# A change to a kernel

A Trainium2 kernel in raw Bass. Each change is traced through the code before it is run; then its result is given, and at the end why.

## The inputs

From the reference program:

~~~python
D_MODEL = 1024
BATCH = 1
SEQ = 512
DEPTH = 1
HEAD_DIM = 64
N_HEADS = 8
N_KV_HEADS = 2
GROUP = N_HEADS // N_KV_HEADS
WINDOW = 128
BLOCK = 128
ATTN_SCALE = HEAD_DIM ** -0.5
ATTN_WIDTH = N_HEADS * HEAD_DIM
KV_WIDTH = N_KV_HEADS * HEAD_DIM
CONV_GROUPS = 8
CONV_WIDTH = CONV_GROUPS * 64
CONV_K = 3
IN_WIDTH = ATTN_WIDTH + 2 * KV_WIDTH + 3 * CONV_WIDTH + 2 * D_MODEL
D_FF = 2816
FFN_CONV_K = 3
NORM_EPS = 1e-5
DEPTH_2 = 2
CHUNK = 64
MIX_WIDTH = D_MODEL
ATT_HEADS = 8
ATT_HEAD_DIM = 64
ATT_WIDTH = ATT_HEADS * ATT_HEAD_DIM
LEFT_CHUNKS = 8
BAND = (LEFT_CHUNKS + 1) * CHUNK
REL_CLIP = 256
RET_HEADS = 4
RET_HEAD_DIM = 128
RET_WIDTH = RET_HEADS * RET_HEAD_DIM
SPLIT_WIDTHS = (ATT_WIDTH, ATT_WIDTH, ATT_WIDTH, ATT_WIDTH,
                RET_WIDTH, RET_WIDTH, RET_WIDTH, RET_WIDTH)
IN_WIDTH_2 = sum(SPLIT_WIDTHS)
EPS = 1e-6
ROPE_BASE = 10000.0
NEG_INF = -1e30
_drawn_inputs = setup_inputs
def setup_inputs(seed=0):
    out = dict(first_inputs(seed))
    for name, value in second_inputs(seed + 1).items():
        if name != "x":
            out[name + "_2"] = value
    return out
def setup_inputs(seed=0):
    import zlib
    import numpy as np
    out = dict(_drawn_inputs(seed))
    spreads = {}
    factors = {'sinks': 7.599, 'ffn_norm': 2.922, 'rel_bias_2': 8.0, 'final_gain_2': 2.867}
    for name, (base, spread) in spreads.items():
        noise = np.random.default_rng([zlib.crc32(name.encode()), seed]).standard_normal(out[name].shape)
        drawn = base * np.exp(spread * noise) if base else spread * noise
        out[name] = __import__('jax').numpy.asarray(drawn.astype(out[name].dtype))
    for name, factor in factors.items():
        out[name] = (out[name] * factor).astype(out[name].dtype)
    return out
~~~

## The kernel

This version passes the check below. Parts that the changes do not touch are left out, as marked.

~~~python
from contextlib import ExitStack
import numpy as np
import concourse.bass as bass
from concourse import mybir
F32 = mybir.dt.float32
F32R = mybir.dt.float32r
I32 = mybir.dt.int32
ALU = mybir.AluOpType
ACT = mybir.ActivationFunctionType
P = 128
SEQ = 512
NB = SEQ // P
D = 1024
KT = D // P
D_FF = 2816
FT = D_FF // P
BAND = 639
MASKED = -1e30
NO_MAX = -3e38
EPS1, EPS2 = 1e-5, 1e-6
RET_HEADS, RET_DIM = 4, 128
FF_PASSES = FT // 2
IN1, BRANCH, OUT1, UP, DOWN = 0, 34, 42, 50, 94
IN2, OUT2, LAYER_UNITS = 116, 148, 40
UNITS = IN2 + 2 * LAYER_UNITS
LAYERS = 2
IN1_TILES = [0, 1, 2, 3, 4, 5, 6, 7, 10, 11, 14, 15, 8, 9, 12, 13, 16, 17] + list(range(18, 34))
IN2_PANELS = [256 * i for i in list(range(6)) + list(range(8, 14)) + [6, 7, 14, 15]]
DOWN_ORDER = [0, 2, 1, 3, 4, 6, 5, 7]
ATT2 = 22
ATT1 = 20
C_MIX, C_BIN, C_FFN, C_FIN, C_GAIN, C_FGAIN, C_CONV = 0, 8, 42, 50, 58, 74, 82
N_COLS = 94
def emptied(u):
    return u + 1 if u < DOWN else u - IN2 + DOWN + 8 + 1
def shape_constants():
    c = np.arange(SEQ)[None, :]
    p = np.arange(P)[:, None]
    table = np.zeros((P, RET_HEADS * SEQ + 2), np.float32)
    for h in range(RET_HEADS):
# ... lines 41 to 46 left out
    table[:, RET_HEADS * SEQ + 1] = np.where(np.arange(P) < 64, -1.0, 1.0)
    return table
def two_pi_parts(scale):
    rest, parts = 2 * np.pi * scale, []
    for _ in range(5):
        unit = 2.0 ** (np.floor(np.log2(rest)) - 8)
        part = np.floor(rest / unit) * unit
        parts.append(float(part))
        rest -= part
    return parts
def two_blocks_kernel(
    nc, x, mix_norm, w_in, b_in, sinks, conv_w, w_attn_branch, w_conv_branch, w_out, ffn_norm, w_up,
    ffn_conv_w, w_down, final_norm, positions_2, norm_gain_2, w_in_2, w_out_2, rel_bias_2,
    final_gain_2, out,
):
    constants = nc.inline_tensor(shape_constants(), name="shape_constants")
    constants = constants if isinstance(constants, bass.AP) else constants.ap()
    band_rows = nc.dram_tensor("band_rows", (16, BAND + 1), F32, kind="Internal").ap()
    base = (nc.sbuf_base + 63) // 64 * 64
    K = 1024
    placed = [base]
    def keep(name, shape, dt):
        size = int(np.prod(shape[1:])) * 4
        t = nc.alloc_sbuf_tensor_at(name, shape, dt, offset=placed[0])
        placed[0] += (size + 31) // 32 * 32
        return t
    raw = keep("raw", [P, 2, 8, 256], F32)
    w_hi = keep("w_hi", [P, 4, 8, P], F32R)
    w_lo = keep("w_lo", [P, 4, 8, P], F32R)
    h = keep("h", [P, KT, SEQ], F32)
    x_hi = keep("x_hi", [P, KT, SEQ], F32R)
    x_lo = keep("x_lo", [P, KT, SEQ], F32R)
    factor = keep("factor", [P, SEQ], F32)
    diagonal = keep("diagonal", [P, NB, P], F32)
    sum_sq = keep("sum_sq", [P, 2, SEQ], F32)
    squares_at = placed[0]
    squares = keep("squares", [P, 2, SEQ], F32)
    ident = keep("ident", [P, P], F32)
    mean = keep("mean", [P, P], F32)
    cols = keep("cols", [P, N_COLS], F32)
    taps = keep("taps", [P, 132], F32)
    last_taps = keep("last_taps", [P, 1, 2, 2], F32)
    early_taps = keep("early_taps", [P, 2, 2, 2], F32)
    gg = keep("gg", [P, KT], F32)
    sink_cols = keep("sink_cols", [P, 8], F32)
    consts = keep("consts", [P, 2], F32)
    peak = keep("peak", [P, 2, 2], F32)
    neg_peak = keep("neg_peak", [P, 2, 2], F32)
    total = keep("total", [P, 2, 2], F32)
    sink_exp = keep("sink_exp", [P, 2, 2], F32)
    share = keep("share", [P, 2, 2], F32)
    r_tok = keep("r_tok", [P, 2, NB], F32)
    ones = keep("ones", [P, P], F32)
    region = placed[0]
    def at(name, shape, dt, kb):
        size = int(np.prod(shape[1:])) * 4
        end = region + int(kb * K) + size
        assert end <= 229344, (name, end - 229344)
        return nc.alloc_sbuf_tensor_at(name, shape, dt, offset=region + int(kb * K))
    x_rows = at("x_rows", [P, NB, D], F32, 0)
    vec_rows = at("vec_rows", [N_COLS, P], F32, 16)
    tap_rows = at("tap_rows", [66, 2, P], F32, 17)
    bias_rows = at("bias_rows", [16, 513], F32, 18)
    band = at("band", [16, BAND + 1], F32, 21)
    gates = at("gates", [P, 16, SEQ], F32, 0)
    attn_hi = at("attn_hi", [P, 4, SEQ], F32R, 32)
    attn_lo = at("attn_lo", [P, 4, SEQ], F32R, 40)
    cb = at("cb", [P, 2, SEQ], F32, 32)
    cc = at("cc", [P, 2, SEQ], F32, 36)
    cx = at("cx", [P, 2, SEQ], F32, 40)
    conv_f = at("conv_f", [P, SEQ], F32, 44)
    conv_in = at("conv_in", [P, SEQ + 2], F32, 84)
    conv_hi = at("conv_hi", [P, 4, SEQ], F32R, 48)
    conv_lo = at("conv_lo", [P, 4, SEQ], F32R, 56)
# ... lines 121 to 154 left out
    angle = at("angle", [P, SEQ], F32, 88)
    turns_i = nc.alloc_sbuf_tensor_at("turns_i", [P, SEQ], I32, offset=squares_at)
    turns_f = nc.alloc_sbuf_tensor_at("turns_f", [P, SEQ], F32, offset=squares_at + 4 * SEQ)
    out_rows = at("out_rows", [P, NB, D], F32, 28)
    scaled = at("scaled", [P, 2, SEQ], F32, 44)
    main = [nc.alloc_psum_tensor(f"main{i}", [P, SEQ], F32) for i in range(4)]
    aux = [nc.alloc_psum_tensor(f"aux{i}", [P, SEQ], F32) for i in range(4)]
    def soft1(i, half, n):
        return (soft1_pair[:, i % 3, half, 0:n] if i % 3 < 2 else squares[:, 0, half * 256:half * 256 + n])
    def soft2(i, half, n):
        return soft2_pair[:, i % 3, half, 0:n] if i % 3 < 2 else squares[:, half, 0:n]
    def sem(name):
        return nc.alloc_semaphore(name)
# ... lines 168 to 194 left out
    diagonal_ready = sem("diagonal_ready")
    factor_spread = sem("factor_spread")
# ... lines 197 to 237 left out
    ret_diagonal = sem("ret_diagonal")
    ret_spread = sem("ret_spread")
# ... lines 240 to 253 left out
    class Steps:
        def __init__(self, engine, semaphore):
            self.engine, self.semaphore, self.n = engine, semaphore, 0
            self.counts = {}
        def then(self, instruction):
            self.n += 1
            instruction.then_inc(self.semaphore, 1)
        def settle(self):
            self.engine.wait_ge(self.semaphore, self.counts.get(self.n, self.n))
        def enter_pass(self, passes_before, per_pass):
            self.first = self.n
            self.counts = {self.n + j: self.engine.snap(passes_before * per_pass + (self.n + j))
                           for j in range(1, per_pass + 1)}
        def leave_loop(self, passes):
            self.n, self.counts = self.first + passes * (self.n - self.first), {}
    def snapped(engine, values):
        return [v if isinstance(v, int) else engine.snap(v) for v in values]
    def pass_taps(j, i):
        return taps[:].rearrange("p (j g i c) -> p j g i c", j=3, g=2, c=2)[:, j, :, bass.ds(i, 1), :]\
            .rearrange("p j g i c -> p j g (i c)")
    def tile_rows(w, k0, kn, c0, cn):
        return w[k0 * P:(k0 + kn) * P, c0:c0 + cn].rearrange("(k p) c -> p k c", p=P)
    def first_slot(u):
        return 2 * (u - ATT1)
    def att_step(i):
        return i // NB, i % NB
# ... lines 280 to 282 left out
    def _(sp):
        def panel(n, first, second):
            if n >= 2:
                sp.wait_ge(lo_ready, 2 * n - 2)
            load(n % 2, first, second)
        def load(slot, first, second):
            sp.dma_start(raw[:, slot, 0:4, :], first).then_inc(raw_loaded[slot], 16)
            sp.dma_start(raw[:, slot, 4:8, :], second).then_inc(raw_loaded[slot], 16)
        def projection(n, w, c0):
            panel(n, tile_rows(w, 0, 4, c0, 256), tile_rows(w, 4, 4, c0, 256))
        def x_chunk(c):
            sp.dma_start(x_rows[:, :, 256 * c:256 * c + 256],
                         x[0, :, 256 * c:256 * c + 256].rearrange("(b p) d -> p b d", p=P))\
                .then_inc(x_loaded[c], 16)
# ... lines 297 to 335 left out
        for i in range(11):
# ... lines 337 to 343 left out
            for j in range(2):
                dst = raw[:, n % 2, 4 * j:4 * j + 4, :].rearrange("p (k c) n -> p k (c n)", c=2)
                src = pair[j].rearrange("p k c n -> p k (c n)")
                sp.dma_start(dst, src).then_inc(raw_loaded[n % 2], 16)
        for layer in range(LAYERS):
            n0 = (IN2 + LAYER_UNITS * layer) // 2
            for i in range(16):
# ... lines 351 to 358 left out
    def _(pe):
        def products(u, bank, rows, right_hi, right_lo, first, last, waits=None):
            for j, r in enumerate(rows):
                if waits:
                    waits(j)
                hi, lo = w_hi[:, u % 4, r, :], w_lo[:, u % 4, r, :]
                pe.matmul(bank, hi, right_hi[j], start=first and j == 0, stop=False)
                pe.matmul(bank, hi, right_lo[j], start=False, stop=False)
                done = pe.matmul(bank, lo, right_hi[j], start=False, stop=last and j == len(rows) - 1)
            return done
        def operands_wait(u):
            pe.wait_ge(lo_ready, u + 1)
            if u >= 4:
                pe.wait_ge(bank_empty, emptied(u - 4))
        def project(u, phase, order=tuple(range(KT)), middle=None, hi=x_hi, lo=x_lo, ready=x_ready,
                    wait=False):
            operands_wait(u)
            bank = main[u % 4][:]
            def tile_wait(j):
                if wait:
                    pe.wait_ge(ready, KT * phase + j + 1)
            for part in range(2):
                some = order[4 * part:4 * part + 4]
                done = products(u, bank, some, [hi[:, k, :] for k in some], [lo[:, k, :] for k in some],
                                part == 0, part == 1, lambda j, part=part: tile_wait(4 * part + j))
                if part == 0 and middle:
                    middle()
            done.then_inc(unit_done, 1)
        def sum_tokens(column, squared):
            for b in range(NB):
                done = pe.matmul(aux[3][:, column + b:column + b + 1], squared[:, b * P:(b + 1) * P],
                                 mean[:, 0:1], start=True, stop=True)
            return done
        def sum_norm(count, norms=1):
            pe.wait_ge(sq_added, count)
            if norms == 2:
                pe.wait_ge(final_added, KT)
            for which in range(norms):
                done = sum_tokens(NB * which, sum_sq[:, which, :])
            done.then_inc(norm_summed, 1)
        def spread_factor(index):
            pe.wait_ge(diagonal_ready, index + 1)
            if index == 3:
                pe.wait_ge(factor_ready, 3)
            pe.matmul(aux[3][:], ones[:], diagonal[:].rearrange("p b s -> p (b s)"),
                      start=True, stop=True).then_inc(factor_spread, 1)
        def turn_v(source, index, bank):
            for b in range(NB):
                done = pe.transpose(bank[:, b * P:(b + 1) * P], source[:, b * P:(b + 1) * P], ident[:])
            done.then_inc(v_turned, 1)
        def mix(i, step, blocks, value, turned):
            pe.wait_ge(turned_ready, 2 * i + 2)
            if i >= 1:
                pe.wait_ge(mixed_read, i)
            for half in range(2):
                for j, kb in enumerate(blocks):
                    done = pe.matmul(aux[3][:, half * P:(half + 1) * P], value(kb),
                                     turned[:, half, j * P:(j + 1) * P],
                                     start=j == 0, stop=j == len(blocks) - 1)
            done.then_inc(mixed, 1)
        def turn(i, half, n, soft):
            pe.wait_ge(probs_ready, 2 * i + half + 1)
            if 2 * i + half >= 1:
                pe.wait_ge(turned_ready, 2 * i + half)
            for j in range(n):
                done = pe.transpose(aux[2][:, j * P:(j + 1) * P],
                                    soft(i, half, n * P)[:, j * P:(j + 1) * P], ident[:])
            done.then_inc(probs_turned, 1)
        def score(i, query, key, n):
            for half in range(2):
                if i >= 1:
                    pe.wait_ge(peaked, 2 * i - 1 + half)
                rows = slice(64 * half, 64 * half + 64)
                pe.matmul(aux[half][:, 0:n * P], query[rows], key[rows], start=True, stop=True)\
                    .then_inc(scored, 1)
        def attention_slot(s, first, blocks, query, key, value, soft, turned):
            if 3 <= s < 19:
                mix(first + s - 3, s - 3, blocks(s - 3), value(s - 3), turned)
            if 2 <= s < 18:
                turn(first + s - 2, 0, len(blocks(s - 2)), soft)
            if s < 16:
                score(first + s, query(s), key(s), len(blocks(s)))
            if 2 <= s < 18:
                turn(first + s - 2, 1, len(blocks(s - 2)), soft)
        pe.wait_ge(ident_ready, 1)
        pe.wait_ge(mix_loaded, 16)
        pe.transpose(aux[3][:, 0:KT], vec_rows[0:KT, :], ident[0:KT, 0:KT]).then_inc(vec_turned, 1)
        def turn_x(k):
            pe.wait_ge(x_loaded[k // 2], 16)
            if k == 3:
                pe.wait_ge(cols_ready, 1)
            if k >= 4:
                pe.wait_ge(h_ready, k - 3)
            for b in range(NB):
                done = pe.transpose(aux[k % 4][:, b * P:(b + 1) * P], x_rows[:, b, k * P:(k + 1) * P],
                                    ident[:])
            done.then_inc(x_turned, 1)
        turn_x(0)
        turn_x(1)
        for k in range(KT):
            if k + 2 < KT:
                turn_x(k + 2)
            if k == 6:
                pe.wait_ge(vec_loaded, 16 * 8)
                pe.wait_ge(h_ready, 5)
                pe.transpose(aux[0][:, 0:N_COLS], vec_rows[:], ident[0:N_COLS, 0:N_COLS])
                for a in range(2):
                    done = pe.transpose(aux[0][:, 128 + 66 * a:194 + 66 * a], tap_rows[:, a, :],
                                        ident[0:66, 0:66])
                done.then_inc(vec_turned, 1)
            pe.wait_ge(x_ready, k + 1)
# ... lines 470 to 479 left out
        def slot1(s):
            attention_slot(s, 0, blocks1, query1, key1, value1, soft1, turned1)
# ... lines 482 to 494 left out
        for u in range(BRANCH, OUT1):
# ... lines 496 to 500 left out
            products(u, main[u % 4][:], range(4), [attn_hi[:, k, :] for k in range(4)],
                     [attn_lo[:, k, :] for k in range(4)], True, True)
            products(u, aux[u % 4][:], range(4, 8), [conv_hi[:, k, :] for k in range(4)],
                     [conv_lo[:, k, :] for k in range(4)], True, True).then_inc(unit_done, 1)
        for u in range(OUT1, UP):
            project(u, 0, hi=merged_hi, lo=merged_lo, ready=merged_ready, wait=u == OUT1)
        for u in range(UP, UP + 4):
            project(u, 1, wait=u == UP)
# ... lines 509 to 512 left out
        with pe.Fori(1, FF_PASSES) as i:
            weights = snapped(pe, [4 * i + UP + part + 1 for part in range(4)])
            banks = snapped(pe, [4 * i + UP + part - 3 for part in range(4)])
            for part in range(4):
# ... lines 517 to 519 left out
                products(u, main[u % 4][:], range(KT), [x_hi[:, k, :] for k in range(KT)],
                         [x_lo[:, k, :] for k in range(KT)], True, True).then_inc(unit_done, 1)
        for u in range(DOWN, IN2):
            panel, c = divmod(u - DOWN, 2)
# ... lines 524 to 539 left out
        for layer in range(LAYERS):
            u0 = IN2 + LAYER_UNITS * layer
            def slot2(s, layer=layer):
                attention_slot(s, 16 + 16 * layer, blocks2, query2, key2, value2, soft2, turned2)
            def ret_mix(r, layer=layer):
                n = 16 * layer + r
                head, j = divmod(r, NB)
                pe.wait_ge(ret_decayed, n + 1)
                if j == 0:
                    if n:
                        pe.wait_ge(ret_read, 4 * layer + head)
                    pe.wait_ge(v_ready, 1 + 8 * layer + 4 + head + 1)
                pe.matmul(aux[2][:, j * P:SEQ], rv[:, j, head * P:(head + 1) * P],
                          decayed[:, r % 2, 0:SEQ - j * P], start=j == 0, stop=j == NB - 1,
                          skip_group_check=True).then_inc(ret_mixed, 1)
            def ret_slot(r, layer=layer):
                n = 16 * layer + r
                if 1 <= r <= 16:
                    ret_mix(r - 1)
                if r >= 6 and (r - 6) % 4 == 0:
                    head = (r - 6) // 4
                    pe.wait_ge(ret_squared, 4 * layer + head + 1)
                    if head:
                        pe.wait_ge(ret_normed, 4 * layer + head)
                    sum_tokens(0, squares[:, head % 2, :]).then_inc(ret_summed, 1)
                if r >= 8 and (r - 8) % 4 == 0:
                    pe.wait_ge(ret_diagonal, 4 * layer + (r - 8) // 4 + 1)
                    pe.matmul(aux[3][:], ones[:], diagonal[:].rearrange("p b s -> p (b s)"),
                              start=True, stop=True).then_inc(ret_spread, 1)
                if r < 16:
                    head, j = divmod(r, NB)
                    if n >= 2:
                        pe.wait_ge(ret_decayed, n - 1)
                    if j == 0:
                        pe.wait_ge(rotated, 8 * layer + 4 + head + 1)
                    pe.matmul(aux[r % 2][:, 0:SEQ - j * P], rk[:, head, j * P:(j + 1) * P],
                              rq[:, head, j * P:SEQ], start=True, stop=True).then_inc(ret_scored, 1)
            for i in range(32):
                u = u0 + i
                def slot(s, i=i, layer=layer):
                    if s % 2 == 0 and 9 <= s // 2 <= 12 or s % 2 == 0 and 21 <= s // 2 <= 24:
                        t = s // 2 - 9 if s // 2 <= 12 else s // 2 - 21 + 4
                        pe.wait_ge(bank_empty, emptied(u0 + s // 2 - 1))
                        if t == 4:
                            pe.wait_ge(mixed_read, 16 * (layer + 2))
                        if t != 0:
                            pe.wait_ge(v_ready, 1 + 8 * layer + t)
                        turn_v(v2_raw[:, (s // 2 - 1) % 2, :], t, aux[3])
                    if ATT2 <= s < ATT2 + 19:
                        if s == ATT2 + 3:
# ... lines 590 to 596 left out
                def middle(i=i, layer=layer):
                    slot(2 * i)
                    if i == 1:
                        sum_norm((3 + layer) * KT, 2 - layer)
                    if i == 2:
                        spread_factor(2 + 2 * layer)
# ... lines 603 to 606 left out
            for i in range(8):
                project(u0 + 32 + i, layer, hi=y_hi, lo=y_lo, ready=y_ready, wait=i == 0)
                if layer == LAYERS - 1 and i >= 1:
                    turn_out = i - 1
                    pe.wait_ge(scaled_ready, turn_out + 1)
                    if turn_out >= 2:
                        pe.wait_ge(out_copied, turn_out - 1)
                    for b in range(NB):
                        done = pe.transpose(aux[turn_out % 2][:, b * P:(b + 1) * P],
                                            scaled[:, turn_out % 2, b * P:(b + 1) * P], ident[:])
                    done.then_inc(out_turned, 1)
        pe.wait_ge(scaled_ready, KT)
        pe.wait_ge(out_copied, KT - 2)
        for b in range(NB):
            done = pe.transpose(aux[1][:, b * P:(b + 1) * P], scaled[:, 1, b * P:(b + 1) * P], ident[:])
        done.then_inc(out_turned, 1)
        sum_norm(5 * KT)
    @block.scalar
    def _(act):
        steps = Steps(act, scalar_step)
        act.dma_start(vec_rows[C_MIX:C_BIN, :], mix_norm[0].rearrange("(t p) -> t p", p=P)).then_inc(mix_loaded, 16)
        for c in (1, 3):
            act.dma_start(x_rows[:, :, 256 * c:256 * c + 256],
                          x[0, :, 256 * c:256 * c + 256].rearrange("(b p) d -> p b d", p=P))\
                .then_inc(x_loaded[c], 16)
        def split(u, loaded=None, done=None):
            if u >= UNITS:
                return
            n = u // 2
            act.wait_ge(raw_loaded[n % 2], 32 * (n // 2 + 1) if loaded is None else loaded)
            if u >= 4:
                act.wait_ge(unit_done, u - 3 if done is None else done)
            act.activation(w_hi[:, u % 4, :, :], raw[:, n % 2, :, (u % 2) * P:(u % 2 + 1) * P],
                           ACT.Copy).then_inc(hi_ready, 1)
        def input_tile(n, k, gain, two=False):
            act.activation(x_hi[:, k, :], h[:, k, :], ACT.Copy, scale=gain).then_inc(x_hi_ready, 1)
            square(n, k, two)
        def square(n, k, two=False):
            last_use = n if two or n % KT == 0 else n - 1
            if last_use >= 1:
                act.wait_ge(sq_added, last_use)
            if two:
                if n > 2 * KT:
                    act.wait_ge(final_added, n - 2 * KT)
                act.activation(squares[:, 1, :], h[:, k, :], ACT.Square,
                               scale=cols[:, C_FIN + k:C_FIN + k + 1])
            act.activation(squares[:, 0 if two else n % 2, :], h[:, k, :], ACT.Square)\
                .then_inc(sq_ready, 1)
        def norm_root(index, norms):
            act.wait_ge(norm_inverted, index + 1)
            act.activation(r_tok[:, 0:norms, :], r_tok[:, 0:norms, :], ACT.Sqrt).then_inc(root_ready, 1)
        def spread(index, target):
            act.wait_ge(factor_spread, index + 1)
            act.activation(target[:], aux[3][:], ACT.Copy).then_inc(factor_ready, 1)
        def exps(i, n, soft, sink=None):
            for half in range(2):
                act.wait_ge(peak_ready, 2 * i + half + 1)
                negative = neg_peak[:, i % 2, half:half + 1]
                if sink is not None:
                    head = sink + half
                    act.activation(sink_exp[:, i % 2, half:half + 1], sink_cols[:, head:head + 1],
                                   ACT.Exp, bias=negative)
                block = soft(i, half, n * P)
                act.activation(block, block, ACT.Exp, bias=negative,
                               accum_out=total[:, i % 2, half:half + 1]).then_inc(exp_ready, 1)
        def copy_turned(i, half, n, turned):
            act.wait_ge(probs_turned, 2 * i + half + 1)
            if i >= 1:
                act.wait_ge(mixed, i)
            act.activation(turned[:, half, 0:n * P], aux[2][:, 0:n * P], ACT.Copy)\
                .then_inc(turned_ready, 1)
        def attention_slot(s, first, blocks, soft, turned, sink):
            if 2 <= s < 18:
                copy_turned(first + s - 2, 0, blocks(s - 2), turned)
            if s < 16:
                exps(first + s, blocks(s), soft, sink(s))
            if 2 <= s < 18:
                copy_turned(first + s - 2, 1, blocks(s - 2), turned)
# ... lines 685 to 699 left out
        def slot1(s):
            attention_slot(s, 0, blocks1, soft1, turned1, lambda s: 2 * (s // NB))
        def attn_round(t):
            act.wait_ge(mixed_read, 4 * t + 4)
            act.activation(attn_hi[:, t, :], q1[:, t, :], ACT.Copy).then_inc(attn_hi_ready, 1)
# ... lines 705 to 740 left out
        def open_gates(m):
            act.wait_ge(bank_empty, 18 + 8 + m + 1)
            for g in range(2):
                tile = 8 * g + m
                done = act.activation(gates[:, tile, :], gates[:, tile, :], ACT.Sigmoid,
                                      bias=cols[:, C_BIN + 18 + tile:C_BIN + 19 + tile])
            done.then_inc(gate_ready, 1)
# ... lines 748 to 763 left out
        def finish_gate(part, count):
            target = gate_y[:, part, :]
            act.wait_ge(up_made, count)
            act.activation(target, target, ACT.Silu).then_inc(silu_ready, 1)
        def finish_value(part, k, count):
            act.wait_ge(g_made, count)
            act.activation(g_hi[:, bass.ds(k, 1), :].rearrange("p k s -> p (k s)"), val_y[:, part, :],
                           ACT.Copy).then_inc(g_hi_ready, 1)
# ... lines 772 to 809 left out
        for u in range(DOWN, IN2):
# ... lines 811 to 818 left out
            if panel in (5, 10):
                n0 = (0 if panel == 5 else 4) + 2 * c
                for n in (n0, n0 + 1):
                    k = DOWN_ORDER[n]
                    act.wait_ge(bank_empty, DOWN + n + 1)
                    act.activation(x_hi[:, k, :], h[:, k, :], ACT.Copy, scale=gg[:, k:k + 1])\
                        .then_inc(x_hi_ready, 1)
                if u >= IN2 - 2:
                    split(u + 4)
                for n in (n0, n0 + 1):
                    square(2 * KT + n, DOWN_ORDER[n], True)
        blocks2 = lambda s: s % NB + 1
        for layer in range(LAYERS):
            u0 = IN2 + LAYER_UNITS * layer
            def slot2(s, layer=layer):
                attention_slot(s, 16 + 16 * layer, blocks2, soft2, turned2, lambda s: None)
            def ret_norm(head, layer=layer):
                act.wait_ge(ret_read, 4 * layer + head + 1)
                act.activation(squares[:, head % 2, :], rq[:, head, :], ACT.Square)\
                    .then_inc(ret_squared, 1)
            def ret_root(head, layer=layer):
                act.wait_ge(ret_inverted, 4 * layer + head + 1)
                act.activation(r_tok[:, 0, :], r_tok[:, 0, :], ACT.Sqrt).then_inc(ret_root_ready, 1)
            def slot(s, layer=layer):
                if ATT2 <= s < ATT2 + 19:
                    slot2(s - ATT2)
                r = s - 43
                if 4 <= r <= 16 and r % 4 == 0:
                    ret_norm(r // 4 - 1)
                if r >= 7 and (r - 7) % 4 == 0:
                    ret_root((r - 7) // 4)
# ... lines 850 to 872 left out
                        .then_inc(swap_ready, 1)
                slot(2 * i + 1)
                act.wait_ge(unit_done, u + 1)
                split(u + 4)
                if i == 0:
                    norm_root(2 + layer, 2 - layer)
                    spread(2 + 2 * layer, factor)
                    if layer == 0:
                        spread(3, swapped)
                if i >= 24:
                    n = 8 * layer + i - 24
                    act.wait_ge(bank_empty, emptied(u))
                    act.activation(gate2[:, u % 4, :], gate2[:, u % 4, :], ACT.Silu)\
                        .then_inc(silu_ready, 1)
                if i >= 25:
                    t = i - 25
                    act.wait_ge(y_made, 8 * layer + t + 1)
                    act.activation(y_hi[:, t, :], gate2[:, (u - 1) % 4, :], ACT.Copy)\
                        .then_inc(y_hi_ready, 1)
            act.wait_ge(y_made, 8 * layer + 8)
            act.activation(y_hi[:, 7, :], gate2[:, (u0 + 31) % 4, :], ACT.Copy).then_inc(y_hi_ready, 1)
            for i in range(8):
                u = u0 + 32 + i
                act.wait_ge(unit_done, u + 1)
                split(u + 4)
                act.wait_ge(bank_empty, emptied(u))
                n = (3 + layer) * KT + i
                if layer < LAYERS - 1:
                    input_tile(n, i, cols[:, C_GAIN + KT + i:C_GAIN + KT + i + 1])
                else:
                    square(n, i)
                    if i >= 1:
                        act.wait_ge(out_turned, i)
                        act.activation(out_rows[:, :, (i - 1) * P:i * P],
                                       aux[(i - 1) % 2][:].rearrange("p (b d) -> p b d", b=NB), ACT.Copy)\
                            .then_inc(out_copied, 1)
        act.wait_ge(out_turned, KT)
        act.activation(out_rows[:, :, (KT - 1) * P:], aux[1][:].rearrange("p (b d) -> p b d", b=NB),
                       ACT.Copy).then_inc(out_copied, 1)
        norm_root(4, 1)
    @block.vector
    def _(dve):
        steps = Steps(dve, vector_step)
        def split(u, rounded=None, done=None):
            if u >= UNITS:
                return
            n = u // 2
            dve.wait_ge(hi_ready, u + 1 if rounded is None else rounded)
            if u >= 4:
                dve.wait_ge(unit_done, u - 3 if done is None else done)
            dve.tensor_tensor(w_lo[:, u % 4, :, :], raw[:, n % 2, :, (u % 2) * P:(u % 2 + 1) * P],
                              w_hi[:, u % 4, :, :].bitcast(F32), ALU.subtract).then_inc(lo_ready, 1)
        def input_rest(n, k, gain):
            dve.wait_ge(x_hi_ready, n + 1)
            dve.scalar_tensor_tensor(x_lo[:, k, :], h[:, k, :], gain, x_hi[:, k, :].bitcast(F32),
                                     ALU.mult, ALU.subtract).then_inc(x_ready, 1)
        def invert_norm(index, eps, two=False):
            dve.wait_ge(norm_summed, index + 1)
            steps.then(dve.tensor_scalar(r_tok[:, 0, :], aux[3][:, 0:NB], eps, None, ALU.add))
            steps.settle()
            if two:
                steps.then(dve.scalar_tensor_tensor(r_tok[:, 1, :], r_tok[:, 0, :], EPS2,
                                                    aux[3][:, NB:2 * NB], ALU.mult, ALU.add))
                steps.settle()
            norms = slice(0, 2 if two else 1)
            dve.reciprocal(r_tok[:, norms, :], r_tok[:, norms, :]).then_inc(norm_inverted, 1)
        def make_diagonal(which):
            for b in range(NB):
                done = dve.tensor_scalar(diagonal[:, b, :], ident[:], r_tok[:, which, b:b + 1], None,
                                         ALU.mult)
            done.then_inc(diagonal_ready, 1)
        def apply_factor(u, target, scale=None):
            if scale is None:
                dve.tensor_tensor(target, main[u % 4][:], factor[:], ALU.mult).then_inc(bank_empty, 1)
            else:
                dve.scalar_tensor_tensor(target, main[u % 4][:], scale, factor[:], ALU.mult, ALU.mult)\
                    .then_inc(bank_empty, 1)
        def soften(i, n, table, scale, start, soft):
            for half in range(2):
                dve.wait_ge(scored, 2 * i + half + 1)
                if i >= 3:
                    dve.wait_ge(probs_turned, 2 * (i - 3) + half + 1)
                dve.tensor_tensor_reduce(
                    soft(i, half, n * P), aux[half][:, 0:n * P], table(half), scale,
                    start(half), ALU.add, ALU.max, peak[:, i % 2, half:half + 1]).then_inc(peaked, 1)
            for half in range(2):
                dve.wait_ge(peaked, 2 * i + half + 1)
                dve.tensor_scalar(neg_peak[:, i % 2, half:half + 1], peak[:, i % 2, half:half + 1],
                                  -1.0, None, ALU.mult).then_inc(peak_ready, 1)
        def read_mixed(i, t, b, target):
            dve.wait_ge(mixed, i + 1)
            for half in range(2):
                rows = slice(64 * half, 64 * half + 64)
                done = dve.tensor_copy(target[rows, t, b * P:(b + 1) * P],
                                       aux[3][rows, half * P:(half + 1) * P])
            done.then_inc(mixed_read, 1)
        def normalise(i, n, soft, with_sink):
            for half in range(2):
                dve.wait_ge(exp_ready, 2 * i + half + 1)
            if with_sink:
                steps.then(dve.tensor_tensor(total[:, i % 2, :], total[:, i % 2, :],
                                             sink_exp[:, i % 2, :], ALU.add))
                steps.settle()
            steps.then(dve.reciprocal(share[:, i % 2, :], total[:, i % 2, :]))
            steps.settle()
            for half in range(2):
                block = soft(i, half, n * P)
                dve.tensor_scalar(block, block, share[:, i % 2, half:half + 1], None, ALU.mult)\
                    .then_inc(probs_ready, 1)
        dve.wait_ge(vec_turned, 1)
# ... lines 983 to 1001 left out
        steps.then(dve.tensor_copy(taps[:], aux[0][:, 128:260]))
        steps.settle()
        dve.tensor_tensor(gg[:], cols[:, C_FIN:C_FIN + KT], cols[:, C_GAIN:C_GAIN + KT], ALU.mult)\
            .then_inc(cols_ready, 1)
        invert_norm(0, EPS1)
        dve.wait_ge(root_ready, 1)
        make_diagonal(0)
        dve.wait_ge(bias_loaded, 16)
        dve.tensor_copy(band[:, 0:383], bias_rows[:, 129:512])
        dve.tensor_copy(band[:, 383:BAND], bias_rows[:, 512:513].to_broadcast((16, 256)))
        dve.memset(band[:, BAND:BAND + 1], 0.0).then_inc(band_ready, 1)
        def slot1(s):
            if s < 16:
                n = min(s % NB + 1, 2)
                table = window[:, 256 - n * P:256]
                soften(s, n, lambda half: table, 0.125,
                       lambda half: sink_cols[:, 2 * (s // NB) + half:2 * (s // NB) + half + 1], soft1)
            if 1 <= s < 17:
                normalise(s - 1, min((s - 1) % NB + 1, 2), soft1, True)
            if 3 <= s < 19:
                read_mixed(s - 3, (s - 3) // NB, (s - 3) % NB, q1)
        def attn_rest(t):
            dve.wait_ge(attn_hi_ready, t + 1)
            dve.tensor_tensor(attn_lo[:, t, :], q1[:, t, :], attn_hi[:, t, :].bitcast(F32),
                              ALU.subtract).then_inc(attn_ready, 1)
        def convolve(t, slot):
            bias_b = cols[:, C_BIN + 6 + t:C_BIN + 7 + t]
# ... lines 1029 to 1048 left out
            dve.tensor_tensor(conv_lo[:, t, :], conv_f[:], conv_hi[:, t, :].bitcast(F32),
                              ALU.subtract).then_inc(conv_ready, 1)
        dve.wait_ge(factor_ready, 1)
        for u in range(IN1, BRANCH):
# ... lines 1053 to 1067 left out
        def merged_rest(m):
            dve.wait_ge(merge_made, m + 1)
            dve.wait_ge(merged_hi_ready, m + 1)
            dve.tensor_tensor(merged_lo[:, m, :], gates[:, m, :], merged_hi[:, m, :].bitcast(F32),
                              ALU.subtract).then_inc(merged_ready, 1)
        for u in range(BRANCH, OUT1):
            m = u - BRANCH
# ... lines 1075 to 1087 left out
        def add_residual(u, k, bank):
            dve.tensor_tensor(h[:, k, :], bank, h[:, k, :], ALU.add).then_inc(bank_empty, 1)
# ... lines 1090 to 1115 left out
        def gated_rest(part, k, count):
            dve.wait_ge(g_made, count)
            dve.wait_ge(g_hi_ready, count)
            tile = [t[:, bass.ds(k, 1), :].rearrange("p k s -> p (k s)") for t in (g_lo, g_hi)]
            dve.tensor_tensor(tile[0], val_y[:, part % 2, :], tile[1].bitcast(F32), ALU.subtract)\
                .then_inc(g_ready, 1)
# ... lines 1122 to 1155 left out
        def take_turns(coarse):
            steps.settle()
            steps.then(dve.tensor_scalar(turns_f[:], angle[:], 1.0 / (2 * np.pi * coarse), None, ALU.mult))
            steps.settle()
            steps.then(dve.tensor_copy(turns_i[:], turns_f[:]))
            steps.settle()
            steps.then(dve.tensor_copy(turns_f[:], turns_i[:]))
            for part in two_pi_parts(coarse):
                steps.settle()
                steps.then(dve.scalar_tensor_tensor(angle[:], turns_f[:], -part, angle[:],
                                                    ALU.mult, ALU.add))
        def rotary_step(step):
# ... lines 1168 to 1175 left out
            else:
                steps.settle()
                steps.then(dve.tensor_scalar(angle[:], angle[:], float(np.float32(3.1415925)),
                                             float(np.float32(-3.1415925)), ALU.min, ALU.max))
                steps.settle()
                dve.tensor_scalar(sin_t[:], angle[:], consts[:, 1:2], None, ALU.mult)\
                    .then_inc(angle_ready, 1)
                steps.then(dve.tensor_scalar(turns_f[:], angle[:], -1.0, None, ALU.mult))
                steps.settle()
                steps.then(dve.tensor_tensor(turns_f[:], turns_f[:], angle[:], ALU.max))
                steps.settle()
                dve.tensor_scalar(cos_t[:], turns_f[:], -1.0, float(np.float32(np.pi / 2)),
                                  ALU.mult, ALU.add).then_inc(angle_ready, 1)
# ... lines 1189 to 1215 left out
        for layer in range(LAYERS):
            u0 = IN2 + LAYER_UNITS * layer
            def slot2(s, layer=layer):
                i = 16 + 16 * layer + s
                t, b = divmod(s, NB)
                if s < 16:
                    soften(i, b + 1, lambda half: rel[:, 2 * t + half, (b + 1) * P - 1::-1], 1.0,
                           lambda half: NO_MAX, soft2)
                if 1 <= s < 17:
                    normalise(i - 1, (s - 1) % NB + 1, soft2, False)
                if 3 <= s < 19:
                    read_mixed(i - 3, (s - 3) // NB, (s - 3) % NB, q2)
            def ret_slot(r, layer=layer):
                n = 16 * layer + r
                if r < 16:
                    head, j = divmod(r, NB)
                    dve.wait_ge(ret_scored, n + 1)
                    if r >= 2:
                        dve.wait_ge(ret_mixed, n - 1)
                    width = SEQ - j * P
                    dve.tensor_tensor(decayed[:, r % 2, 0:width], aux[r % 2][:, 0:width],
                                      decay[:, head, 0:width], ALU.mult).then_inc(ret_decayed, 1)
                if r >= 4 and r % 4 == 0 and r <= 16:
                    head = r // 4 - 1
                    dve.wait_ge(ret_mixed, 16 * layer + r)
                    dve.tensor_copy(rq[:, head, :], aux[2][:]).then_inc(ret_read, 1)
                if r >= 6 and (r - 6) % 4 == 0:
                    head = (r - 6) // 4
                    dve.wait_ge(ret_summed, 4 * layer + head + 1)
                    steps.then(dve.tensor_scalar(r_tok[:, 0, :], aux[3][:, 0:NB], 8.0, EPS2,
                                                 ALU.mult, ALU.add))
                    steps.settle()
                    dve.reciprocal(r_tok[:, 0, :], r_tok[:, 0, :]).then_inc(ret_inverted, 1)
                if r >= 7 and (r - 7) % 4 == 0:
                    head = (r - 7) // 4
                    dve.wait_ge(ret_root_ready, 4 * layer + head + 1)
                    for b in range(NB):
                        done = dve.tensor_scalar(diagonal[:, b, :], ident[:], r_tok[:, 0, b:b + 1], None,
                                                 ALU.mult)
                    done.then_inc(ret_diagonal, 1)
                if r >= 8 and (r - 8) % 4 == 0:
                    head = (r - 8) // 4
                    dve.wait_ge(ret_spread, 4 * layer + head + 1)
                    dve.tensor_tensor(rq[:, head, :], aux[3][:], rq[:, head, :], ALU.mult)\
                        .then_inc(ret_normed, 1)
            def slot(s):
                if ATT2 <= s < ATT2 + 19:
                    if s == ATT2:
                        dve.wait_ge(masked, layer + 1)
                    slot2(s - ATT2)
                if s >= 43:
                    if s == 43 and layer == 0:
                        dve.wait_ge(decay_loaded, 16)
                    ret_slot(s - 43)
            def rotate_straight(n):
                dve.wait_ge(swap_ready, n + 1)
                dve.tensor_tensor(straight[:], straight[:], cos_t[:], ALU.mult)\
                    .then_inc(straight_ready, 1)
            def gate_tile(t, u, layer=layer):
                dve.wait_ge(silu_ready, 2 * 11 + 8 * layer + t + 1)
                source = q2[:, t, :] if t < 4 else rq[:, t - 4, :]
                if t >= 4:
                    dve.wait_ge(ret_normed, 4 * layer + t - 3)
                dve.tensor_tensor(gate2[:, u % 4, :], gate2[:, u % 4, :], source, ALU.mult)\
                    .then_inc(y_made, 1)
            def gate_rest(t, u, layer=layer):
                dve.wait_ge(y_hi_ready, 8 * layer + t + 1)
                dve.tensor_tensor(y_lo[:, t, :], gate2[:, u % 4, :], y_hi[:, t, :].bitcast(F32),
                                  ALU.subtract).then_inc(y_ready, 1)
            for i in range(32):
                u = u0 + i
# ... lines 1287 to 1291 left out
                if i == 0:
                    split(u + 4)
                    invert_norm(2 + layer, EPS2 if layer else EPS1, two=layer == 0)
                    dve.wait_ge(root_ready, 3 + layer)
                    make_diagonal(1 - layer)
                    dve.wait_ge(factor_ready, 3 + 2 * layer)
                    if layer == 0:
                        make_diagonal(0)
                        dve.wait_ge(factor_ready, 4)
                if i < 4:
# ... lines 1302 to 1335 left out
            for i in range(8):
# ... lines 1337 to 1339 left out
                add_residual(u, i, main[u % 4][:])
                if layer < LAYERS - 1:
                    if i >= 1:
                        input_rest(3 * KT + i - 1, i - 1, cols[:, C_GAIN + KT + i - 1:C_GAIN + KT + i])
                else:
                    dve.wait_ge(bank_empty, emptied(u))
                    if i >= 2:
                        dve.wait_ge(out_turned, i - 1)
                    dve.tensor_scalar(scaled[:, i % 2, :], h[:, i, :], cols[:, C_FGAIN + i:C_FGAIN + i + 1],
                                      None, ALU.mult).then_inc(scaled_ready, 1)
            if layer < LAYERS - 1:
                dve.wait_ge(bank_empty, emptied(u0 + 39))
                input_rest(3 * KT + 7, 7, cols[:, C_GAIN + KT + 7:C_GAIN + KT + 8])
        invert_norm(4, EPS2)
        dve.wait_ge(root_ready, 5)
        dve.wait_ge(out_copied, KT)
        for b in range(NB):
            dve.tensor_scalar(out_rows[:, b, :], out_rows[:, b, :], r_tok[:, 0, b:b + 1], None, ALU.mult)\
                .then_inc(out_ready, 1)
    @block.gpsimd
    def _(pool):
        steps = Steps(pool, pool_step)
        steps.then(pool.memset(ident[:], 0.0))
        steps.then(pool.memset(mean[:], 1.0 / D))
        steps.then(pool.memset(ones[:], 1.0))
        steps.then(pool.memset(window[:], 0.0))
        steps.settle()
        pool.affine_select(out=ident[:], in_=ident[:], compare_op=ALU.not_equal, fill=1.0, base=0,
                           pattern=[[-1, P]], channel_multiplier=1).then_inc(ident_ready, 1)
        steps.then(pool.affine_select(out=window[:], in_=window[:], compare_op=ALU.is_gt, fill=MASKED,
                                      base=0, pattern=[[1, 256]], channel_multiplier=-1))
        steps.settle()
        steps.then(pool.affine_select(out=window[:], in_=window[:], compare_op=ALU.is_ge, fill=MASKED,
                                      base=P, pattern=[[-1, 256]], channel_multiplier=1))
        steps.settle()
        pool.memset(conv_in[:, 0:2], 0.0).then_inc(ident_ready, 1)
        def gather(n0, norms_read, buffers=2):
            for k in range(KT):
                tile = squares[:, k % buffers, :]
                pool.wait_ge(sq_ready, n0 + k + 1)
                if k == 0:
                    if norms_read:
                        pool.wait_ge(norm_summed, norms_read)
                    pool.tensor_copy(sum_sq[:, 0, :], tile).then_inc(sq_added, 1)
                else:
                    pool.wait_ge(sq_added, n0 + k)
                    pool.tensor_tensor(sum_sq[:, 0, :], sum_sq[:, 0, :], tile, ALU.add)\
                        .then_inc(sq_added, 1)
        gather(0, 0)
        gather(KT, 1)
        pool.wait_ge(merged_ready, KT)
        pool.wait_ge(unit_done, UP)
        pool.memset(up_in[:, :, 0:2], 0.0).then_inc(ident_ready, 1)
        gather(2 * KT, 2, buffers=1)
        for layer in range(LAYERS):
            pool.wait_ge(rel_loaded, 16 * (layer + 1))
            pool.memset(rel[0:64, :, 0:64], MASKED).then_inc(masked, 1)
            for n in range(8 * layer, 8 * layer + 8):
                pool.wait_ge(swap_ready, n + 1)
                if n == 0:
                    pool.wait_ge(rotary_ready, 2)
                steps.then(pool.tensor_tensor(swapped[:], swapped[:], sin_t[:], ALU.mult))
                steps.settle()
                pool.wait_ge(straight_ready, n + 1)
                target = (rq if n % 8 < 4 else rk)[:, n % 4, :]
                pool.tensor_tensor(target, straight[:], swapped[:], ALU.add).then_inc(rotated, 1)
            gather((3 + layer) * KT, 3 + layer)
    block_cm.__exit__(None, None, None)
_INS = ["x", "mix_norm", "w_in", "b_in", "sinks", "conv_w", "w_attn_branch", "w_conv_branch", "w_out",
        "ffn_norm", "w_up", "ffn_conv_w", "w_down", "final_norm", "positions_2", "norm_gain_2",
        "w_in_2", "w_out_2", "rel_bias_2", "final_gain_2"]
_OUT = ((1, 512, 1024), "float32")
def kernel(**inputs):
# ... lines 1413 to 1415 left out
    from concourse.bass_utils import run_bass_kernel_spmd as _run
    nc = _bacc.Bacc("TRN2", target_bir_lowering=False, num_devices=1)
    arrays, args = {}, []
    for name in _INS:
        a = _np.ascontiguousarray(inputs[name])
        arrays[f"in_{name}_dram"] = a
        args.append(nc.dram_tensor(f"in_{name}_dram", a.shape, _mybir.dt.from_np(a.dtype),
                                   kind="ExternalInput").ap())
    shape, dtype = _OUT
    args.append(nc.dram_tensor("out_dram", shape, _mybir.dt.from_np(_np.dtype(dtype)),
                               kind="ExternalOutput").ap())
    two_blocks_kernel(nc, *args)
    r = _run(nc, [arrays], core_ids=[0])
    return r.results[0]["out_dram"]
~~~

## The check

Each version is built for the chip and then run in the instruction-level simulator with its race detector on. The run must end, and the outputs must be finite and agree with the reference within bounds. A version can fail by a data race, a semaphore race, a deadlock, NaN or inf, wrong values, a read of memory that it has not written, or a refusal by the build. The simulator fills memory that was never written with NaN and refuses most reads of bytes that still belong to an earlier tile. The race detector takes semaphore waits and drains, with what follows from them, as order. Queue order serves between TensorE's matmuls and transposes, except in the row-tile case below; on another engine it does not order a compute instruction's write after an earlier compute instruction's read, whatever the distance. It also counts as data races, when nothing orders them, two engines on one PSUM bank and 32-partition quadrant, reads included; two matmuls from different row tiles of one tiling mode into one bank and quadrant; and two Pool instructions in which different Q7 cores both read or both write the same 16 partitions, the cores being counted from each operand's start partition. A wait on an engine's compute instruction covers its earlier compute instructions. Most reads of SBUF or PSUM bytes last written under another tensor's name are refused, padding included.

## Change 1, to the kernel above

~~~diff
--- before.py
+++ after.py
@@ -77,8 +77,10 @@
     x_hi = keep("x_hi", [P, KT, SEQ], F32R)
     x_lo = keep("x_lo", [P, KT, SEQ], F32R)
     factor = keep("factor", [P, SEQ], F32)
-    diagonal = keep("diagonal", [P, NB, P], F32)
+    diag_hi = keep("diag_hi", [P, NB, P], F32R)
+    sum_sq_at = placed[0]
     sum_sq = keep("sum_sq", [P, 2, SEQ], F32)
+    diag_lo = nc.alloc_sbuf_tensor_at("diag_lo", [P, NB, P], F32R, offset=sum_sq_at + 4 * SEQ)
     squares_at = placed[0]
     squares = keep("squares", [P, 2, SEQ], F32)
     ident = keep("ident", [P, P], F32)
@@ -96,7 +98,7 @@
     sink_exp = keep("sink_exp", [P, 2, 2], F32)
     share = keep("share", [P, 2, 2], F32)
     r_tok = keep("r_tok", [P, 2, NB], F32)
-    ones = keep("ones", [P, P], F32)
+    ones = keep("ones", [P, P], F32R)
     region = placed[0]
     def at(name, shape, dt, kb):
         size = int(np.prod(shape[1:])) * 4
@@ -396,12 +398,16 @@
             for which in range(norms):
                 done = sum_tokens(NB * which, sum_sq[:, which, :])
             done.then_inc(norm_summed, 1)
+        def spread_diagonal():
+            pe.matmul(aux[3][:], ones[:], diag_hi[:].rearrange("p b s -> p (b s)"),
+                      start=True, stop=False)
+            return pe.matmul(aux[3][:], ones[:], diag_lo[:].rearrange("p b s -> p (b s)"),
+                             start=False, stop=True)
         def spread_factor(index):
             pe.wait_ge(diagonal_ready, index + 1)
             if index == 3:
                 pe.wait_ge(factor_ready, 3)
-            pe.matmul(aux[3][:], ones[:], diagonal[:].rearrange("p b s -> p (b s)"),
-                      start=True, stop=True).then_inc(factor_spread, 1)
+            spread_diagonal().then_inc(factor_spread, 1)
         def turn_v(source, index, bank):
             for b in range(NB):
                 done = pe.transpose(bank[:, b * P:(b + 1) * P], source[:, b * P:(b + 1) * P], ident[:])
@@ -564,8 +570,7 @@
                     sum_tokens(0, squares[:, head % 2, :]).then_inc(ret_summed, 1)
                 if r >= 8 and (r - 8) % 4 == 0:
                     pe.wait_ge(ret_diagonal, 4 * layer + (r - 8) // 4 + 1)
-                    pe.matmul(aux[3][:], ones[:], diagonal[:].rearrange("p b s -> p (b s)"),
-                              start=True, stop=True).then_inc(ret_spread, 1)
+                    spread_diagonal().then_inc(ret_spread, 1)
                 if r < 16:
                     head, j = divmod(r, NB)
                     if n >= 2:
@@ -891,6 +896,8 @@
                         .then_inc(y_hi_ready, 1)
             act.wait_ge(y_made, 8 * layer + 8)
             act.activation(y_hi[:, 7, :], gate2[:, (u0 + 31) % 4, :], ACT.Copy).then_inc(y_hi_ready, 1)
+            if layer == LAYERS - 1:
+                act.activation(neg_peak[:, 0, 0:1], neg_peak[:, 0, 0:1], ACT.Sqrt, scale=0.0)
             for i in range(8):
                 u = u0 + 32 + i
                 act.wait_ge(unit_done, u + 1)
@@ -936,11 +943,15 @@
                 steps.settle()
             norms = slice(0, 2 if two else 1)
             dve.reciprocal(r_tok[:, norms, :], r_tok[:, norms, :]).then_inc(norm_inverted, 1)
-        def make_diagonal(which):
+        def make_diagonal(which, ready=diagonal_ready):
             for b in range(NB):
-                done = dve.tensor_scalar(diagonal[:, b, :], ident[:], r_tok[:, which, b:b + 1], None,
-                                         ALU.mult)
-            done.then_inc(diagonal_ready, 1)
+                steps.then(dve.tensor_scalar(diag_hi[:, b, :], ident[:], r_tok[:, which, b:b + 1], None,
+                                             ALU.mult))
+            steps.settle()
+            for b in range(NB):
+                done = dve.scalar_tensor_tensor(diag_lo[:, b, :], ident[:], r_tok[:, which, b:b + 1],
+                                                diag_hi[:, b, :].bitcast(F32), ALU.mult, ALU.subtract)
+            done.then_inc(ready, 1)
         def apply_factor(u, target, scale=None):
             if scale is None:
                 dve.tensor_tensor(target, main[u % 4][:], factor[:], ALU.mult).then_inc(bank_empty, 1)
@@ -1249,10 +1260,7 @@
                 if r >= 7 and (r - 7) % 4 == 0:
                     head = (r - 7) // 4
                     dve.wait_ge(ret_root_ready, 4 * layer + head + 1)
-                    for b in range(NB):
-                        done = dve.tensor_scalar(diagonal[:, b, :], ident[:], r_tok[:, 0, b:b + 1], None,
-                                                 ALU.mult)
-                    done.then_inc(ret_diagonal, 1)
+                    make_diagonal(0, ret_diagonal)
                 if r >= 8 and (r - 8) % 4 == 0:
                     head = (r - 8) // 4
                     dve.wait_ge(ret_spread, 4 * layer + head + 1)
@@ -1361,7 +1369,7 @@
         steps = Steps(pool, pool_step)
         steps.then(pool.memset(ident[:], 0.0))
         steps.then(pool.memset(mean[:], 1.0 / D))
-        steps.then(pool.memset(ones[:], 1.0))
+        steps.then(pool.memset(ones[:].bitcast(F32), 1.0))
         steps.then(pool.memset(window[:], 0.0))
         steps.settle()
         pool.affine_select(out=ident[:], in_=ident[:], compare_op=ALU.not_equal, fill=1.0, base=0,
~~~

### Trace

1. Hunks in order.
 - Allocation: `diagonal` becomes `diag_hi` (F32R, 2048 bytes per partition). `diag_lo` (F32R) is laid at `sum_sq_at + 4 * SEQ`, inside `sum_sq`.
 - `ones` becomes F32R, same size.
 - PE: `spread_diagonal` issues two matmuls into `aux[3]`; `spread_factor` uses it.
 - PE: `ret_slot` uses it with `ret_spread`.
 - ACT: one in-place Sqrt on `neg_peak[:, 0, 0:1]`, last layer only.
 - DVE: `make_diagonal(which, ready)` writes `diag_hi` under `vector_step`, settles, then writes `diag_lo`.
 - DVE: `ret_slot` calls `make_diagonal(0, ret_diagonal)`.
 - Pool: the memset of `ones` goes through an F32 bitcast.

2. Bytes. `sum_sq` is 2 * 512 * 4 = 4096 bytes per partition. `diag_lo` starts 2048 bytes in and holds 4 * 128 * 4 = 2048 bytes, so it is exactly `sum_sq[:, 1, :]`. It does not reach `sum_sq[:, 0, :]` or `squares`. `placed[0]` advances as before, so `region` and everything behind it stay put. Space is unchanged.

3. Who uses `sum_sq[:, 1, :]` under its own name? In the printed code Pool's `gather` writes only `sum_sq[:, 0, :]`. PE reads index 1 only in `sum_norm(..., norms=2)`, reached by `sum_norm((3 + layer) * KT, 2 - layer)` at layer 0. The other calls there, layer 1 and `sum_norm(5 * KT)`, use one norm. The writer that increments `final_added` is in left-out lines; its input is `squares[:, 1, :]`, which ACT writes in `square(..., two=True)` during the DOWN panels.

4. Question: can that writer hit `diag_lo` while the second spread (index 1) is still read by PE? ACT's `spread(1, ...)` waits `factor_spread >= 2`, which the second of the two matmuls raises. ACT issues the two-norm squares later, and they raise `sq_ready`. Any consumer of those squares must follow ACT, hence follows PE's read. The index 1 calls themselves are not printed, but the count is forced: index 2 at layer 0 needs `diagonal_ready >= 3`, with index 0 printed and one in between. That ordering holds whether the hidden writer is DVE or Pool.

5. Question: is `sum_sq[:, 1, :]` read under its name after bytes last written as `diag_lo`? The diagonals at indices 0 and 1 leave `diag_lo` data there. Before the change those bytes had never been written when the final sum began, and an add that reads such unwritten bytes here would fail the check, so the first of the KT additions must overwrite rather than accumulate. PE waits `final_added` to reach KT = 8, so the whole tile is by then under the name `sum_sq`.

6. Other direction at layer 0, i = 0. PE reads index 1 and raises `norm_summed` to 3 on the last sum. DVE's `invert_norm(2, ..., two=True)` waits `norm_summed >= 3`, then `make_diagonal(1)` writes `diag_lo`. The write follows the read and also the earlier writer, through `final_added`. PE next reads `diag_lo` under its last writer's name. Layer 1's gather writes index 0 only, so it cannot disturb `diag_lo` during retention either.

7. `make_diagonal` by hand, with step count n. Four `tensor_scalar` writes take it to n + 4; `steps.settle()` waits for n + 4 on a semaphore only DVE increments through `steps`. Four subtracts then read `diag_hi`. This wait gives the race detector its order for the read-after-write on VectorE, where, by the Trainium skill, the DRAIN after each op alone does not make a same-engine read safe. Unsettled earlier steps are included in n, so the wait cannot be met early. Inside the `Fori` the counts are snapped per pass; the printed calls lie outside it, and `leave_loop` restores n, so later counts include the extra four steps.

8. Rewrite hazards on `diag_hi`, `diag_lo` and `r_tok`. DVE's new reads of `diag_hi` and `r_tok` come before the increment of `ready`, which is on the last subtract. First trip: `diagonal_ready` 1, PE spread, `factor_spread` 1, ACT, `factor_ready` 1, and DVE has `dve.wait_ge(factor_ready, 1)`. Layer 0: `make_diagonal(1)`, then the wait for `factor_ready` 3, then `make_diagonal(0)`, then the wait for 4. Layer 1: the wait for `factor_ready` 5. Every rewrite follows a chain through the last subtract and both matmuls.

9. Retention. Head 0: r = 7 makes the diagonal, and at r = 8 PE waits `ret_diagonal` 1 and DVE waits `ret_spread` 1. Head 1 writes `r_tok` at r = 10 and the diagonal at r = 11, after that wait. The last head: r = 19 and r = 20, with `ret_spread` 4; layer 1 counts 5 to 8. The removed block had no wait except the kept `ret_root_ready`, so nothing is lost. The added settle waits on DVE alone and adds no cycle.

10. PSUM. The matmul pair covers all 512 columns of `aux[3]`, one bank: the first with `start=True` clears the bits and overwrites, and the second has `start=False` and adds. Nothing is issued between them on PE. The Trainium skill states that MATMULs start and complete in program order. The increment sits on the second, so ACT and DVE read only after both, and accesses before the pair wait as before on `diagonal_ready` or `ret_diagonal`.

11. Operands. Both matmul operands are F32R, the pairing that `products` already uses; N = 512 fits one bank. `diag_hi` is written as F32R by `tensor_scalar`, and `diag_lo` by the same form as `input_rest`, with `diag_hi` read through `bitcast(F32)`. All SBUF operands start at partition 0.

12. `ones` is written as F32 through a bitcast and read as F32R. It is the same tensor name and the value 1.0 is exact. Is the builder willing to feed an F32R matmul from bytes an F32 memset wrote? The Trainium skill does not say. This stays the main unresolved builder risk. Order is sound: Pool settles before the `affine_select` that raises `ident_ready`, which PE waits for first.

13. Values. Each column of the spread sums one diagonal entry: rounded r plus the rounded remainder, times 1. Off the diagonal both parts are 0. Two parts recover nearly the fp32 value, as the weight splits do.

14. The added Sqrt. It reads and writes `neg_peak[:, 0, 0:1]`. Last DVE writer: `soften` with i = 46 (46 % 2 = 0), followed by `peak_ready`, which ACT waited on. Question: ACT read these bytes as `bias` in `exps(46)`; does anything order this write after it? ACT queue order would not count. But `exp_ready` from that Exp is waited on in DVE's `normalise(46)`, DVE later raises `y_made` to 16, and ACT waits `y_made >= 8 * layer + 8` = 16 just above. The chain closes it. The value is the square root of a zero, with a finite peak, and nobody reads it later.

15. Weighing. No race, hang or wrong value follows from printed lines. The riskiest new access is `diag_lo` over `sum_sq[:, 1, :]`, closed by `dve.wait_ge(norm_summed, index + 1)` and by ACT's wait on `factor_spread`. A refusal over the bitcast memset, or an unseen use of `sum_sq[:, 1, :]`, remains possible. The forecast is that the version passes.

Verdict before the run: it passes the check (chance of passing: 77 in 100).

### Result

The version passed the check.

## Why change 1 passed

A near version was refused by the build:

~~~text
AssertionError: memset: ap has dtype dt.float32r, which MEMSET cannot write (the compiler back end fails NEFF generation with NCC_IXCG864, an ISA check); memset a float32 bitcast of the access pattern instead, ap.bitcast(dt.float32), which fills it with the constant's float32 bits (a float32r matmul truncates the low 12 mantissa bits of whatever the tile holds)
  line 1435, in kernel: two_blocks_kernel(nc, *args)
  line 1367, in two_blocks_kernel: @block.gpsimd
  line 1372, in _: steps.then(pool.memset(ones[:], 1.0))
~~~

From that version to this one:

~~~diff
--- before.py
+++ after.py
@@ -1370,5 +1370,5 @@
         steps.then(pool.memset(ident[:], 0.0))
         steps.then(pool.memset(mean[:], 1.0 / D))
-        steps.then(pool.memset(ones[:], 1.0))
+        steps.then(pool.memset(ones[:].bitcast(F32), 1.0))
         steps.then(pool.memset(window[:], 0.0))
         steps.settle()
~~~

The change turns `ones` into an F32R tensor because the spread now multiplies it with F32R `diag_hi` and `diag_lo`. Its one writer is a Pool memset, and that is where the near version broke: `pool.memset(ones[:], 1.0)` handed MEMSET a float32r access pattern, and the build refused it. The rule comes from the message: MEMSET cannot write dt.float32r; a float32 bitcast of the pattern is accepted. This version writes `ones[:].bitcast(F32)`, the only line that differs. The message adds that a float32r matmul truncates the low 12 mantissa bits of what the tile holds; 1.0 has none set, so the fill is exact.

The other delicate place is `diag_lo` lying over `sum_sq[:, 1, :]`. At layer 0 PE sums that half with `norms == 2` after `pe.wait_ge(final_added, KT)`, and DVE rewrites it as `diag_lo` only after `dve.wait_ge(norm_summed, index + 1)`. PE then reads it after `pe.wait_ge(diagonal_ready, index + 1)`, which the last subtract raises. Between the two halves of `make_diagonal`, `steps.settle()` orders the read of `diag_hi` after its write.

On a chip. No chip run of this version is shown, and a pass in the simulator leaves that open.

The trace in hindsight. The forecast was right. Step 12 held the deciding line but left the bitcast memset as "the main unresolved builder risk"; the pass and the message settle it: the float32 bitcast is what MEMSET accepts. Step 6 closed the overlay at layer 0. Steps 4 and 5 inferred the writer that raises `final_added`, and the index 1 spread, from left-out lines; the pass settles that doubt for the simulator. No printed number proves false: 2048 bytes for `diag_lo`, `norm_summed` 3, `y_made` 16 and i = 46 recount correctly.

To carry over. When a tensor's dtype is changed to float32r for a matmul, check each instruction that writes it: MEMSET cannot write float32r; a float32 bitcast of the pattern is accepted.
